# A change to a kernel

A Trainium2 kernel in raw Bass. Each change is traced through the code before it is run; then its result is given, and at the end why.

## The inputs

From the reference program:

~~~python
D_MODEL = 1024
BATCH = 1
SEQ = 1024
DEPTH = 1
MIX_WIDTH = D_MODEL
PLE_DIM = 256
DA_WIDTH = MIX_WIDTH // 2
DA_HEADS = 4
DA_V_DIM = DA_WIDTH // DA_HEADS
DA_HEAD_DIM = DA_V_DIM // 2
ROT_DIM = DA_HEAD_DIM // 4
ROPE_THETA = 500000.0
Q_BLOCK = 128
HG_WIDTH = MIX_WIDTH - DA_WIDTH
HG_HEADS = 4
HG_KEY_DIM = HG_WIDTH // HG_HEADS
HG_VAL_DIM = HG_WIDTH // HG_HEADS
CHUNK = 64
D_FF = 2816
CONV_WIDTH = 3
EPS = 1e-6
IN_SPLIT_SIZES = (
    DA_HEADS * 2 * DA_HEAD_DIM,
    DA_HEADS * 2 * DA_HEAD_DIM,
    DA_HEADS * DA_V_DIM,
    HG_HEADS * HG_KEY_DIM,
    HG_HEADS * HG_KEY_DIM,
    HG_HEADS * HG_KEY_DIM,
    HG_HEADS * HG_VAL_DIM,
    HG_HEADS * HG_VAL_DIM,
)
IN_COLS = sum(IN_SPLIT_SIZES)
IN_SPLIT_POINTS = tuple(int(c) for c in np.cumsum(IN_SPLIT_SIZES)[:-1])
HEAD_DIM = 64
CONV_HEADS = 4
ATTN_HEADS = 8
SGU_HEADS = 4
CONV_W = CONV_HEADS * HEAD_DIM
ATTN_W = ATTN_HEADS * HEAD_DIM
SGU_W = SGU_HEADS * HEAD_DIM
D_MIX = CONV_W + ATTN_W + SGU_W
def setup_inputs(seed=0):
    out = dict(first_inputs(seed))
    for name, value in second_inputs(seed + 1).items():
        if name != "x":
            out[name + "_2"] = value
    return out
def setup_inputs(seed=0):
    import zlib
    import numpy as np
    out = dict(_drawn_inputs(seed))
    spreads = {}
    factors = {'lam_q1': 64.0,
     'hg_lb_gamma': 3.104,
     'ffn_conv_b': 5.149,
     'norm_ple_g': 6.537,
     'q_norm_g_2': 5.144,
     'k_norm_g_2': 7.132,
     'sgu_norm_g_2': 6.376,
     'sgu_b_2': 4.696,
     'norm3_g_2': 36.358}
    for name, (base, spread) in spreads.items():
        noise = np.random.default_rng([zlib.crc32(name.encode()), seed]).standard_normal(out[name].shape)
        drawn = base * np.exp(spread * noise) if base else spread * noise
        out[name] = jnp.asarray(drawn.astype(out[name].dtype))
    for name, factor in factors.items():
        out[name] = (out[name] * factor).astype(out[name].dtype)
    return out
~~~

## The kernel

This version passes the check below. Parts that the changes do not touch are left out, as marked.

~~~python
import itertools
from contextlib import ExitStack
import numpy as np
import concourse.bass as bass
from concourse import mybir
F32 = mybir.dt.float32
F32R = mybir.dt.float32r
I32 = mybir.dt.int32
ALU = mybir.AluOpType
ACT = mybir.ActivationFunctionType
AX_X = mybir.AxisListType.X
P = 128
T = 1024
# ... lines 14 to 19 left out
HEADS = 4
# ... lines 21 to 42 left out
U_DA = 0
U_HG = U_DA + 3 * HEADS
U_OUT = U_HG + 5 * HEADS
# ... lines 46 to 66 left out
SPREAD = tuple(range(N_DA, N_HG + HEADS - 1))
# ... lines 68 to 91 left out
class Plan:
    def __init__(self, turn, n_pairs, depths, prior, orders):
# ... lines 94 to 108 left out
        self.index = {kind: n for n, kind in enumerate(self.kinds)}
        self.depth_of = {m: jj for ms in self.groups for jj, m in enumerate(ms)}
        self.group_of = {m: g for g, ms in enumerate(self.groups) for m in ms}
        self.slot = [[o for first, o in orders if n >= first][-1][n % 4] for n in range(self.entries)]
        self.before = [max([m for m in range(n) if self.slot[m] == self.slot[n]], default=None)
                       for n in range(self.entries)]
# ... lines 115 to 120 left out
        for g, ms in enumerate(self.groups):
# ... lines 122 to 152 left out
        for ms in self.groups:
            for jj, m in enumerate(ms):
# ... lines 155 to 198 left out
def da_fill(h):
    return (U_DA + 3 * h + 4, 3) if h + 1 < HEADS else (U_HG + 1, 2)
# ... lines 201 to 210 left out
def hg_fill(h):
    return (U_HG + 5 * (h + 1), 3)
def hg_slots(h):
    steps = filling(*hg_fill(h), 1)[0]
    counts = (5, 6, 3, 3, 2, 3, 2, 4, 2, 1, 2, 1, 2, 3, 2, 2, 2, 3)
    slots = [[steps.pop(0) for _ in range(n)] for n in counts]
    return slots
def out_fill():
    steps = filling(U_OUT, KT, 1, HEADS, 0, 51)[0]
    counts = (2, 5, 4, 3, 3, 3, 3, 3, 3, 3, 3, 3, 2, 3, 2, 2, 2, 2)
    return [[steps.pop(0) for _ in range(n)] for n in counts]
def out_bank(j, hf):
    return 6 + hf if j % 2 and j < 6 else hf
def out_tail():
    return [filling(U_OUT, KT, 1, HEADS, a, b)[0] for a, b in ((51, 55), (55, 60), (60, 64))]
def sb_fill(p):
    return (U_SB + 3 * (p + 1), 3)
def sb_slots(p):
    n = 2 * NSEG + 2
    if p + 1 == HEADS:
        return filling(*sb_fill(p), n)
    steps = filling(*sb_fill(p), 1)[0]
    counts = [3] * 8 + [2] * 4 + [1] * 4 + [2] * 2 + [1] * 8
    return [[steps.pop(0) for _ in range(m)] for m in counts]
S_SUM = 13
def bass_two_blocks(nc, io):
    ctx = ExitStack()
    with ctx:
        def at(name, cols, off, dt=F32, parts=P):
            shape = [parts, *cols] if isinstance(cols, tuple) else [parts, cols]
            return nc.alloc_sbuf_tensor_at(name, shape, dt, offset=SBUF_BASE + off)
        def sem(name):
            return ctx.enter_context(nc.semaphore(name))
        KB = 1024
        a_hi = at("a_hi", (KT, T), 0, F32R)
        a_lo = at("a_lo", (KT, T), 32 * KB, F32R)
        b_hi = at("b_hi", (KT, T), 64 * KB, F32R)
        b_lo = at("b_lo", (KT, T), 96 * KB, F32R)
        x = at("x", (KT, T), 128 * KB)
        mix = at("mix", (KT, T), 128 * KB)
        w_raw = at("w_raw", (2, T), 160 * KB)
        w_hi = at("w_hi", (2, T), 168 * KB, F32R)
        w_lo = at("w_lo", (2, T), 176 * KB, F32R)
        rstd = at("rstd", T, 184 * KB)
        TMP = 188 * KB
        pad_a = at("pad_a", (2, 1032), TMP)
        sq = at("sq", (2, 1032), TMP)
        c_buf = at("c_buf", T, TMP + 8256)
        ss = at("ss", T, TMP + 8256 + 4096)
        CST = TMP + 8256 + 8192
        ident = at("ident", P, CST)
        cst = at("cst", 104, CST + 512)
        vec = at("vec", NVEC, CST + 928)
        VEC_END = CST + 928 + (4 * NVEC + 31) // 32 * 32
        der = at("der", NDER, VEC_END)
        SM_END = VEC_END + (4 * NDER + 31) // 32 * 32
        rows = at("rows", (2, 16), SM_END)
        dsum = at("dsum", (2, 2, KT), SM_END + 128)
        rsm = at("rsm", P, SM_END + 256)
        guard = at("guard", P, SM_END + 256 + 512)
        one = cst[:, 0:1]
        invf = cst[:, 4:5]
        lower_rows, upper_rows = cst[:, 72:104], cst[:, 56:88]
# ... lines 274 to 280 stand in the diff
        mg_hi = [at(f"mg_hi{k}", T, S0 + o * KB, F32R) for k, o in enumerate((8, 12, 36, 52))]
        mg_lo = [at(f"mg_lo{k}", T, S0 + o * KB, F32R) for k, o in enumerate((4, 32, 48, 24))]
        dq = [at("dq_even", (2, T), S0), at("dq_odd", (2, T), 144 * KB)]
        dqs = [[at(f"dqs{m}_even", T, (152 + 4 * m) * KB, F32R) for m in range(2)],
               [at(f"dqs{m}_odd", T, TMP + 8256 + 4096 * m, F32R) for m in range(2)]]
        dkk = [[at(f"dkk{m}_even", T, S0 + (53 + 4 * m) * KB, F32R) for m in range(2)],
               [at(f"dkk{m}_odd", T, TMP + 4096 * m, F32R) for m in range(2)]]
        dkl = [at("dkl_even", T, S0 + 4 * KB, F32R), at("dkl_odd", T, 148 * KB, F32R)]
        dqz = [at("dqz0", T, S0 + 28 * KB, F32R), at("dqz1", T, S0 + 36 * KB, F32R)]
        dv = at("dv", T, S0 + 8 * KB)
        dvt = at("dvt", (KT, P), S0 + 12 * KB)
        de0 = at("de0", (2, T), S0 + 16 * KB)
        de1 = at("de1", T, S0 + 24 * KB)
        dwt = at("dwt", (2, HALF), S0 + 32 * KB)
        cosm = at("cosm", T, S0 + 40 * KB)
        sinm = at("sinm", T, S0 + 44 * KB)
        ang = at("ang", T, S0 + 49 * KB)
        ang2 = at("ang2", (2, 64), S0 + 53 * KB)
        ang0 = at("ang0", 64, S0 + 53 * KB + 512)
        third_hi = at("third_hi", T, S0 + 24 * KB, F32R)
        third_lo = at("third_lo", T, S0 + 32 * KB, F32R)
        other_q = dvt[:, :, :].rearrange("p c e -> p (c e)")
        posi = at("posi", 64, S0 + 57 * KB, mybir.dt.int32)
        turns_ = at("turns_", (3, 64), S0 + 58 * KB)
        turn_ = [turns_[:, n, :] for n in range(3)]
        hq = [at("hq_even", T, S0), at("hq_odd", T, TMP)]
        hz = [[at("hzf_even", T, S0 + 4 * KB), at("hzb_even", T, S0 + 8 * KB)],
              [at("hzf_odd", T, TMP + 4 * KB), at("hzb_odd", T, TMP + 8256 + 4096)]]
        hv = at("hv", T, S0 + 12 * KB)
        hg = at("hg", T, S0 + 16 * KB)
        hvt = at("hvt", (KT, P), S0 + 20 * KB)
        hk = at("hk", (2, T), S0 + 24 * KB)
        hf_ = at("hf", (2, T), S0 + 32 * KB)
        hqd = at("hqd", (2, T), S0 + 40 * KB)
        hdec = at("hdec", 2 * (T - 8), S0 + 48 * KB)
        hatt = at("hatt", T, S0 + 56 * KB)
        hkd = at("hkd", (KT, P), S0 + 60 * KB)
        hkd_flat = hkd[:, :, :].rearrange("p c e -> p (c e)")
        hmask = at("hmask", (LEVELS, P), TMP + 8256, I32)
        def decays(l):
            if l == 0:
                return hf_, 0
            return hdec, 2 * (T - (T >> (l - 1)))
        def strided(tile, first, *dims):
            whole = tile[:, :, :] if len(tile.shape) == 3 else tile[:, :]
            return bass.AP(tensor=whole.tensor, offset=first, ap=[whole.ap[0], *dims])
        def diagonal(tile, r):
            return tile[:, :].rearrange("p (c t) -> p c t", t=P)[:, :, 32 * r:32 * r + 32]
        def halves(tile, l, first, n):
            hs = 1 << l
            return strided(tile, first, [2 * hs, n // (2 * hs)], [T + hs, 2], [1, hs])
        sk = [at("sk_even", (2, T), S0), at("sk_odd", (2, T), 128 * KB)]
        sv = at("sv", T, S0 + 8 * KB)
        svt = at("svt", (KT, P), S0 + 12 * KB)
        sb = at("sb", (4, HALF), S0 + 16 * KB)
        sa = at("sa", (4, HALF), S0 + 24 * KB)
        srem = at("srem", (2, T + 8), S0 + 32 * KB)
        sw = at("sw", (4, HALF), S0 + 41 * KB)
        swt = at("swt", (4, HALF), S0 + 49 * KB)
        hsm = at("hsm", T // 4, S0 + 57 * KB)
# ... lines 341 to 351 left out
        p_raw = [at(f"p_raw{k}", T, S0 + o * KB) for k, o in enumerate((32, 56))]
        e_hi = at("e_hi", (PT, T), S0 + 40 * KB, F32R)
        e_lo_ = [at(f"e_lo_{k}", T, S0 + o * KB, F32R) for k, o in enumerate((32, 56))]
# ... lines 355 to 359 left out
        class Operands:
            def __init__(self, name, places, squares, ring_at, stage_at, raw_at, sum_at):
                self.comb = [[at(f"{name}_comb{n}{j}", (4, HALF), pl[n] * KB, F32R) for n in range(2)]
                             for j, pl in enumerate(places)]
                self.stage = [at(f"{name}_stage{j}", (4, HALF), pl[1] * KB) for j, pl in enumerate(places)]
                self.lower = [[at(f"{name}_lower{n}{j}", T, pl[2 + n] * KB, F32R) for n in range(2)]
                              for j, pl in enumerate(places)]
                self.first = [[at(f"{name}_first{n}{j}", HALF, pl[4 + n] * KB, F32R) for n in range(2)]
                              for j, pl in enumerate(places)]
                self.square = [at(f"{name}_square{t}", T, squares[t] * KB) for t in range(2)]
                self.ring = [[at(f"{name}_ring{n}{r}", (3, HALF), o[n] * KB, F32R) for n in range(2)]
                             for r, o in enumerate(ring_at)]
                self.wait_ = [at(f"{name}_wait{r}", (3, HALF), o * KB) for r, o in enumerate(stage_at)]
                self.raw = [quarter] + [[at(f"{name}_raw{jj}{i}", HALF, o * KB)[:, :] for i, o in enumerate(os)]
                                        for jj, os in enumerate(raw_at)]
                self.sums = [asum, chunk] + [at(f"{name}_sum{jj}", HALF, o * KB) for jj, o in enumerate(sum_at)]
# ... lines 376 to 397 left out
        def last_first(of):
            if of is of1:
# ... lines 400 to 415 left out
        def banks(a, n=2):
            return ps[:, a:a + n, :].rearrange("p a b -> p (a b)")
        gate_row, conv, upper = banks(5), banks(5), ps[:, 7, :]
# ... lines 419 to 422 left out
        factors = nc.dram_tensor("factors", (len(SPREAD), KT, P), F32, kind="Internal").ap()
# ... lines 424 to 428 left out
        w_split = sem("w_split")
# ... lines 430 to 445 left out
        fac_in = sem("fac_in")
# ... lines 447 to 487 left out
        decayed = sem("decayed")
# ... lines 489 to 539 left out
        f_hi = sem("f_hi")
        f_lo = sem("f_lo")
# ... lines 542 to 550 left out
        sv_ready = sem("sv_ready")
        qk2_ready = sem("qk2_ready")
        g_sq = sem("g_sq")
        g_done = sem("g_done")
        qk_high = sem("qk_high")
        a_free = sem("a_free")
        qk_low = sem("qk_low")
        e_mm = sem("e_mm")
        e_out = sem("e_out")
        block = ctx.enter_context(nc.Block())
        @block.sync
        def _(sp_):
            for k in range(KT):
                sp_.dma_start(x[:, k, :], io["x"][:, k, :]).then_inc(x_in[k], 16)
                if k < 2:
                    sp_.dma_start(w_raw[:, k, :], io["w_mix"][k]).then_inc(w_in[k], 16)
                elif k == 2:
                    sp_.dma_start(ident[:, :], io["ident"]).then_inc(param_in, 16)
            def load_mix(u):
                sp_.wait_ge(w_split, u - 1)
                sp_.dma_start(w_raw[:, u % 2, :], io["w_mix"][u]).then_inc(w_in[u % 2], 16)
            for u in range(2, 5):
                load_mix(u)
            for n, order in enumerate((2, 0, 1)):
                sp_.wait_ge(cs_ready, n + 1)
                sp_.dma_start(rope[order].rearrange("f (b t) -> (f b) t", t=64), turn_[order][:, :]
                              ).then_inc(cs_out, 16)
            sp_.wait_ge(cs_clear, 3)
            sp_.wait_ge(cs_out, 48)
            for n, m, r in ((2, sinm, 0), (0, sinm, 8), (2, sinm, 64), (0, sinm, 72), (1, cosm, 0),
                            (1, cosm, 8), (1, cosm, 64), (1, cosm, 72)):
                sp_.dma_start(m[r:r + 8, :], rope[n]).then_inc(cs_in, 16)
            sp_.wait_ge(acc_free, half_no(U_DA, 1))
            for r in (0, 64):
                sp_.dma_start(ang[r:r + 8, :], dq[0][r + 8:r + 16, 1, :]).then_inc(swapped, 16)
                sp_.dma_start(ang[r + 8:r + 16, :], dq[0][r:r + 8, 1, :]).then_inc(swapped, 16)
            def swap_rows(h, i):
                t = 1 - i
                sp_.wait_ge(acc_free, half_no(U_DA + 3 * h + i, 1))
                if i:
                    sp_.wait_ge(qk_ready, 2 * h + 1)
                elif h > 1:
                    sp_.wait_ge(st_sum, N_DA + h - 1)
                else:
                    sp_.wait_ge(qk_ready, 2)
                for r in (0, 64):
                    sp_.dma_start(ang[r:r + 8, :], dq[h % 2][r + 8:r + 16, t, :]).then_inc(swap_dma, 16)
                    sp_.dma_start(ang[r + 8:r + 16, :], dq[h % 2][r:r + 8, t, :]).then_inc(swap_dma, 16)
            def pad_queries(h):
                sp_.wait_ge(qk_high, 4 * h + 4)
                sp_.wait_ge(scored, 2 * KT * h)
                for m in range(2):
                    r = slice(64 * m, 64 * m + 64)
                    sp_.dma_start(dqz[m][r, :].bitcast(F32), dqs[h % 2][m][r, :].bitcast(F32)).then_inc(z_in, 16)
            def spread_factors(n):
                i = SPREAD.index(n)
                sp_.wait_ge(st_inv, n + 1)
                sp_.dma_start(factors[i], rsm[0:P:16, :]).then_inc(fac_out, 16)
                sp_.wait_ge(fac_out, 16 * (i + 1))
# ... lines 610 to 616 stand in the diff
                load_mix(u)
            for h in range(1, HEADS):
                swap_rows(h, 0)
                load_mix(U_DA + 3 * h + 4)
                if h > 1:
                    spread_factors(N_DA + h - 2)
                swap_rows(h, 1)
                load_mix(U_DA + 3 * h + 5)
                pad_queries(h)
                load_mix(U_DA + 3 * h + 6)
            spread_factors(N_DA + HEADS - 2)
            def weights(name, u0, n, cols=(T, T), first=0, skip=0):
                src = io[name]
                def load(i, s, u):
                    sp_.wait_ge(w_split, u - 1)
                    sp_.dma_start(w_raw[:, s, 0:cols[s]],
                                  src[bass.ds(2 * i + s + skip, 1), :, 0:cols[s]].rearrange("u p n -> (u p) n")
                                  ).then_inc(w_in[s], 16)
                with sp_.Fori(first, n // 2, 1) as i:
                    for s in range(2):
                        load(i, s, u0 + 2 * i + s)
            def load_quarter(ff, name, q, i):
                if q == 0 and i % 2 and ff.turn == 0:
                    sp_.wait_ge(w_split, U_OUT)
                elif q == 0:
                    sp_.wait_ge(w_split, (U_PLE, U_PLE2)[ff.turn] - 1 + i // 2)
                elif i == 0:
                    sp_.wait_ge(s_ready, ff.sum_no["pair", q - 1, E_S2])
                elif i == 1:
                    sp_.wait_ge(s_ready, ff.sum_no["pair", q - 1, E_S4])
                    if q == 1:
                        sp_.wait_ge(e_lo, ff.entry(0, E_A12) + 1)
                elif i == 2:
                    sp_.wait_ge(e_lo, ff.entry(q - 1, E_S3) + 1)
                else:
                    sp_.wait_ge(e_lo, ff.entry(q - 1, E_A22) + 1)
                    sp_.wait_ge(s_ready, ff.sum_no["pair", q - 1, E_S1])
                sp_.dma_start(quarter[i], io[name][2 * q + i // 2, :, i % 2 * HALF:(i % 2 + 1) * HALF]
                              ).then_inc(quarter_in[i], 16)
            for u in range(U_HG + 4, U_OUT):
                if u > U_HG + 5 and (u - U_HG) % 5 == 1:
                    spread_factors(N_HG + (u - U_HG) // 5 - 2)
                load_mix(u)
            for k in range(2 * KT):
                u = U_OUT + k
                sp_.wait_ge(w_split, u - 1)
                sp_.dma_start(w_raw[:, u % 2, 0:HALF], io["w_out"][k]).then_inc(w_in[u % 2], 16)
                if k == 0:
                    spread_factors(N_HG + HEADS - 2)
                if k == 1:
                    sp_.wait_ge(acc_full, half_no(U_OUT - 1, 1))
                if 1 <= k <= KT:
                    sp_.dma_start(xpart[k - 1][:, :], io["x"][:, KORD[k - 1], :]).then_inc(x_in[k - 1], 16)
                if k == 4:
                    load_quarter(FF1, "w_gu", 0, 3)
                    load_quarter(FF1, "w_gu", 0, 1)
            def load_down(ff, of, name, m, i):
                g, jj = ff.group_of[m], ff.depth_of[m]
                q = ff.n_pairs - 1
# ... lines 676 to 735 left out
            def feed_forward_weights(ff, of, first, second, p_name, emb_name, u0):
# ... lines 737 to 762 left out
                for g, ms in enumerate(ff.groups):
                    for at_ in range(7):
                        load_block(ff, of, 7 * g + at_ + 4)
                        i = {0: 3, 2: 0, 3: 2, 5: 1}.get(at_)
                        if i is not None and g + 1 < len(ff.groups):
# ... lines 768 to 776 left out
            def spread_qk_factors(p):
# ... lines 778 to 781 left out
                for t in range(2):
                    for hh in range(2):
                        src = qk_factors[p - 1, :, 2 * t + hh, :].rearrange("(o r) c -> o r c", o=1)
                        sp_.dma_start(spread_qk[64 * hh:64 * hh + 64, t, :].rearrange("p (r c) -> p r c", r=4),
                                      src.to_broadcast([64, 4, T // 4])).then_inc(qk_fac_in, 16)
            for u in range(U_SB, U_OUT2):
# ... lines 788 to 790 left out
                sp_.wait_ge(w_split, u - 1)
# ... lines 792 to 799 left out
        def _(pool):
# ... lines 801 to 809 left out
            def split(u0, n, cols=(T, T)):
                def one_unit(u, s, turn, high_there, calm=None):
                    if not high_there:
# ... lines 813 to 816 left out
                        nc.gpsimd.tensor_tensor(w_hi[:, s, 0:cols[s]], w_raw[:, s, 0:cols[s]],
                                                zero.to_broadcast([P, cols[s]]), ALU.add).then_inc(w_hi_done, 1)
# ... lines 819 to 821 left out
                    nc.gpsimd.tensor_tensor(w_lo[:, s, 0:cols[s]], w_raw[:, s, 0:cols[s]],
                                            w_hi[:, s, 0:cols[s]].bitcast(F32), ALU.subtract).then_inc(w_split, 1)
                if u0 == 0:
                    for u in range(n, U_HG + 5):
# ... lines 826 to 830 left out
            def split_ahead(u):
# ... lines 832 to 834 left out
                nc.gpsimd.tensor_tensor(w_hi[:, s, :], w_raw[:, s, :], zero.to_broadcast([P, T]),
                                        ALU.add).then_inc(w_hi_done, 1)
                pool.wait_ge(w_hi_done, u + 1)
                nc.gpsimd.tensor_tensor(w_lo[:, s, :], w_raw[:, s, :], w_hi[:, s, :].bitcast(F32),
                                        ALU.subtract).then_inc(w_split, 1)
# ... lines 840 to 846 left out
            def lows_and_sums(ff, u0, cols, q):
                for u in range(u0, u0 + KT):
                    s = u % 2
                    pool.wait_ge(w_hi_done, u + 1)
                    nc.gpsimd.tensor_tensor(w_lo[:, s, 0:cols], w_raw[:, s, 0:cols],
                                            w_hi[:, s, 0:cols].bitcast(F32), ALU.subtract).then_inc(w_split, 1)
# ... lines 853 to 861 left out
            def feed_forward(ff, of, u0):
                tt = nc.gpsimd.tensor_tensor
                def unit_low(u):
                    pool.wait_ge(w_hi_done, u + 1)
                    tt(w_lo[:, u % 2, :], w_raw[:, u % 2, :], w_hi[:, u % 2, :].bitcast(F32),
                       ALU.subtract).then_inc(w_split, 1)
# ... lines 868 to 934 left out
                for ms in ff.groups:
                    for lows_of, sums_of in ((E_A22, E_S1), (E_A11, E_S3), (E_S1, E_S2), (E_A12, None),
# ... lines 937 to 939 left out
                        if sums_of is not None:
# ... lines 941 to 946 left out
            def first_low(u, hi, lo):
                pool.wait_ge(w_hi_done, u + 1)
                nc.gpsimd.tensor_tensor(lo, w_raw[:, u % 2, :], hi.bitcast(F32), ALU.subtract).then_inc(w_split, 1)
            pool.wait_ge(w_split, 1)
# ... lines 951 to 956 left out
            pool.wait_ge(w_split, U_OUT)
# ... lines 958 to 969 left out
        def _(pe):
            mm = nc.tensor.matmul
            def k_step(u, hf, k, s, hi, lo, nk, bank=None, free=None, at_=None):
                bank = hf if bank is None else bank
                n = k if at_ is None else at_
                if n == 0 and hf == 0:
                    pe.wait_ge(w_split, u + 1)
                if n == 0 and free is not None:
# ... lines 978 to 988 left out
            def gemm_half(u, hf, s, hi, lo, nk, wait_k=None, first=0, end=None):
                for k in range(first, nk if end is None else end):
# ... lines 991 to 996 left out
            def fill_out(slot):
                for u, hf, k in slot:
# ... lines 999 to 1004 left out
                    if k == 0:
                        if hf == 0:
                            pe.wait_ge(w_split, u + 1)
# ... lines 1008 to 1016 left out
            def gated_half(u, hf, k):
                if k == 0 and hf == 0:
                    pe.wait_ge(w_split, u + 1)
# ... lines 1020 to 1036 left out
            def head_sums(bank=7):
                for g, src in enumerate((c_buf, ss)):
# ... lines 1039 to 1042 left out
            def head_bcast(n):
                pe.wait_ge(st_inv, n + 1)
                for g, bank in enumerate((4, 2)):
                    for r in (0, 2, 1, 3):
                        rows_ = slice(64 * (r // 2), 64 * (r // 2) + 64)
                        for hh in range(2):
                            at_ = 32 * r + 16 * g + 8 * hh
                            last = mm(ps[64 * hh:64 * hh + 64, bank + r // 2, 256 * (r % 2):256 * (r % 2) + 256],
                                      ident[rows_, at_:at_ + 1].to_broadcast([64, 64]), hsm[rows_, :],
                                      start=True, stop=True)
                last.then_inc(st_bc, 1)
            def row_sums(*sources, first=0, more=False):
                for n, src in enumerate(sources):
                    ends = n + 1 == len(sources)
                    for half, ones in enumerate((lower_rows, upper_rows)):
# ... lines 1058 to 1071 left out
            def row_bcast(n, bank, src=rsm):
                pe.wait_ge(st_inv, n + 1)
                for c in (0, 4, 1, 5, 2, 6, 3, 7):
                    rows_ = slice(64 * (c // 4), 64 * (c // 4) + 64)
                    last = mm(ps[:, bank + c // 4, (c % 4) * P:(c % 4 + 1) * P],
                              ident[rows_, 16 * c:16 * c + 1].to_broadcast([64, P]), src[rows_, :],
# ... lines 1078 to 1111 left out
            def downward(ff, of, g, at_):
# ... lines 1113 to 1121 left out
                for jj, m in enumerate(ms):
# ... lines 1123 to 1208 left out
            def first_steps(u, k, free=None):
# ... lines 1210 to 1221 left out
                pe.wait_ge(w_split, u + 1)
# ... lines 1223 to 1249 left out
            pe.wait_ge(w_split, U_DA + 3)
# ... lines 1251 to 1258 left out
            mm(ps[:, 5, 0:2], one[0:64, :].to_broadcast([64, P]), der[0:64, DER["lamp"]:DER["lamp"] + 2],
# ... lines 1260 to 1335 left out
            for h in range(HEADS):
                u = U_HG + 5 * h
# ... lines 1338 to 1348 left out
                transposes(hv, 2, v_tr)
                pe.wait_ge(ksum_ready, h + 1)
                for r in range(4):
                    last = mm(ps[32 * r:32 * r + 32, 6, 0:2 * P], one.to_broadcast([P, 32]), diagonal(hatt, r),
# ... lines 1353 to 1426 left out
            def embedding(n, q0, h0, u0, turn):
                if not turn:
                    pe.wait_ge(e_out, KT + 6)
                for at_, k in enumerate(KFIN):
# ... lines 1431 to 1620 left out
        def _(dve):
# ... lines 1622 to 1638 left out
            def leave_half(u, hf, dst, bank=None):
                dve.wait_ge(acc_full, half_no(u, hf))
                tt(dst[:, hf * HALF:(hf + 1) * HALF], ps[:, hf if bank is None else bank, :], rstd[:, hf * HALF:(hf + 1) * HALF],
                   ALU.mult).then_inc(acc_free, 1)
            def evict(slot, u0, dsts):
                for u, hf in finished(slot):
                    leave_half(u, hf, dsts[u - u0])
# ... lines 1646 to 1667 left out
            def da_guard(h):
                if h:
                    dve.wait_ge(st_sum, N_DA + h)
                sums = dsum[:, h % 2, 0, :].rearrange("p (c o) -> p c o", o=1).to_broadcast([P, KT, 16])
# ... lines 1672 to 1679 left out
            def angles():
# ... lines 1681 to 1684 left out
                for n, off in enumerate((0.0, 0.25)):
# ... lines 1686 to 1689 left out
                both = a.rearrange("p (o t) -> p o t", o=1).to_broadcast([P, 2, 64])
# ... lines 1691 to 1726 left out
            tt(w_lo[:, 0, :], w_raw[:, 0, :], w_hi[:, 0, :].bitcast(F32), ALU.subtract).then_inc(w_split, 1)
# ... lines 1728 to 1741 left out
            def row_max(h, qt, m):
                g = KT * h + qt
                dve.wait_ge(scored, 2 * g + m + 1)
                step(nc.vector.reduce_max(rows[:, m, 0:1], banks(2 + 2 * m), AX_X))
# ... lines 1746 to 1784 left out
            def da_norm(h):
                dve.wait_ge(fac_in, 16 * (h + 1))
                stt(mix[:, h, :], mix[:, h, :], dcol("subln"), spread[:, :], ALU.mult,
                    ALU.mult).then_inc(mix_ready, 1)
            turn_first(1)
            turn_first(0)
            leave_half(U_DA + 2, 0, dv[:, :], 4)
            dve.wait_ge(dve_step, steps[0])
            rotate_first(1)
            rotate_first(0)
            for t in (1, 0):
                for m in range(2):
                    low(0, t, m)
            leave_half(U_DA + 2, 1, dv[:, :], 7)
            bounds()
            leave(U_DA + 3, dq[1][:, 1, :])
            for h in range(HEADS):
                u_next = da_fill(h)[0]
                slots = da_slots(h)
                if h + 1 < HEADS:
                    next_ = [dq[(h + 1) % 2][:, 0, :], dv[:, :], dq[h % 2][:, 1, :] if h + 2 < HEADS else hq[0][:, :]]
                else:
                    next_ = [hz[0][0][:, :], hz[0][1][:, :]]
                for qt in range(KT):
                    if qt:
                        combine(h, qt - 1)
                    row_max(h, qt, 0)
                    row_max(h, qt, 1)
                    if qt == 2 and h:
                        da_root(h - 1)
                    if qt == 3 and h:
                        da_norm(h - 1)
                    if qt == 0 and h:
                        da_inverse(h - 1)
                    if qt:
                        evict(sum(slots[3 * qt - 3:3 * qt], []), u_next, next_)
                    if h + 1 < HEADS:
                        if qt == 1:
                            rotate(h + 1, 1, 0)
                            rotate(h + 1, 1, 1)
                        elif qt == 2:
                            rotate(h + 1, 1, 2)
                        elif qt == 4:
                            for part in range(3):
                                rotate(h + 1, 0, part)
                        elif qt == 5:
                            low(h + 1, 1, 0)
                        elif qt == 6:
                            low(h + 1, 1, 1)
                combine(h, KT - 1)
                da_guard(h)
                evict(sum(slots[3 * KT - 3:3 * KT], []), u_next, next_)
                if h + 1 < HEADS:
                    low(h + 1, 0, 0)
                    low(h + 1, 0, 1)
                evict(sum(slots[3 * KT:], []), u_next, next_)
            def chunks(buf, size):
                return buf.rearrange("p (n t) -> p n t", t=size)
            def hg_norm(h, bank=None):
                if bank is None:
                    dve.wait_ge(fac_in, 16 * (HEADS + h + 1))
# ... lines 1846 to 1852 stand in the diff
                dve.wait_ge(f_hi, F_MIX + k + 1)
                tt(lo[:, :], mix[:, k, :], hi[:, :].bitcast(F32), ALU.subtract).then_inc(f_lo, 1)
            def add_part(slot):
                for u, hf in finished(slot, HEADS):
                    k, c = u - U_OUT, slice(hf * HALF, (hf + 1) * HALF)
                    dve.wait_ge(acc_full, half_no(u, hf))
                    dve.wait_ge(x_in[k], 32)
                    tt(xpart[k][:, c], ps[:, out_bank(k, hf), :], xpart[k][:, c], ALU.add).then_inc(acc_free, 1)
            def weights_low(u):
                dve.wait_ge(w_hi_done, u + 1)
                tt(w_lo[:, u % 2, :], w_raw[:, u % 2, :], w_hi[:, u % 2, :].bitcast(F32),
                   ALU.subtract).then_inc(w_split, 1)
            for h in range(HEADS):
                u = U_HG + 5 * h
                hqh, hzh = hq[h % 2], hz[h % 2]
                o = (h + 1) % 2
                next_ = [hq[o][:, :], hz[o][0][:, :], hz[o][1][:, :]]
                u_next = hg_fill(h)[0]
                slots = hg_slots(h) if h + 1 < HEADS else out_fill()
                def leaves(slot):
                    if h + 1 < HEADS:
                        evict(slot, u_next, next_)
                    else:
                        add_part(slot)
                def decay_pairs(l):
                    src, first = decays(l)
                    dst, to = decays(l + 1)
                    n = T >> (l + 1)
                    step(tt(strided(dst, to, [n, 2], [1, n]), strided(src, first, [2 * n, 2], [2, n]),
                            strided(src, first + 1, [2 * n, 2], [2, n]), ALU.mult))
                if h == 2:
                    for k in range(2):
                        mix_low(k, ma_lo[k], ma_hi[k])
                elif h == 3:
                    mix_low(2, ma_lo[2], ma_hi[2])
                for d in range(2):
                    j = HEADS * d + h
                    dve.wait_ge(sig_done, 4 * h + 2 * d + 2)
                    step(ts(hf_[:, d, :], hf_[:, d, :], dcol("omlb", j), dcol("lb", j), ALU.mult, ALU.add))
                    step(ts(hk[:, d, :], hk[:, d, :], dcol("omlb", j), None, ALU.mult))
# ... lines 1893 to 1900 stand in the diff
                    da_inverse(HEADS - 1)
                    da_root(HEADS - 1)
# ... lines 1903 to 1908 stand in the diff
                if h == 0:
                    da_norm(HEADS - 1)
# ... lines 1911 to 1922 stand in the diff
                    b = slice(32 * r, 32 * r + 32)
                    on = ident[b, b].bitcast(I32).rearrange("p (o t) -> p o t", o=1).to_broadcast([32, KT, 32])
                    ins = nc.vector.copy_predicated(chunks(hatt[b, :], P)[:, :, b], on,
                                                    ps[b, 6, 0:2 * P].rearrange("p (n t) -> p n t", t=32))
                ins.then_inc(att_put, 1)
                dve.wait_ge(q_first, h + 1)
                def decay(l, g):
                    hs, n = 1 << l, HALF >> (l + 1)
                    src, first = decays(l)
                    nb = T >> l
                    at_ = first + g * (nb // 2)
                    k_, q_ = halves(hk, l, g * HALF, HALF), halves(hqd, l, g * HALF, HALF)
                    tt(k_, k_, strided(src, at_ + 1, [2, n], [nb - 1, 2], [0, hs]),
                       ALU.mult).then_inc(k_decayed, 1)
                    tt(q_, q_, strided(src, at_ + nb + 1, [2, n], [-nb - 1, 2], [0, hs]),
                       ALU.mult).then_inc(decayed, 1)
                def put(l, g):
                    i = 15 * h + 1 + 2 * l + g
                    dve.wait_ge(att_put, i - 1 if l or g else i)
                    mask = hmask[:, l, :].rearrange("p (o t) -> p o t", o=1).to_broadcast([P, 4, P])
                    out = hatt[:, g * HALF:(g + 1) * HALF].rearrange("p (c t) -> p c t", t=P)
                    data = ps[:, (4, 2)[l % 2] + g, :].rearrange("p (c t) -> p c t", t=P)
                    nc.vector.copy_predicated(out, mask, data).then_inc(att_put, 1)
                dve.wait_ge(hmask_in, 16)
                for l in range(LEVELS):
                    if l:
                        decay_pairs(l)
                    for g in range(2):
                        i = 2 * l + g
                        dve.wait_ge(lvl_mm, 15 * h + 2 + i)
                        if l:
                            dve.wait_ge(decayed, 14 * h + i - 1)
                        decay(l, g)
                        if i == 2 * LEVELS - 1:
                            leaves(slots[i - 2])
                        put(l, g)
                        if h + 1 == HEADS and i in (4, 8):
# ... lines 1960 to 1966 stand in the diff
                    weights_low(u + 8)
                for d in range(2):
                    n = 2 * h + d
                    dve.wait_ge(kv_mm, n + 1)
                    far, first = decays(LEVELS)
                    order = range(KT) if d == 0 else range(KT - 1, -1, -1)
                    order = list(order)
                    for a, c in zip(order[:-1], order[1:]):
                        kv = ps[:, 4 + a // 4, (a % 4) * P:(a % 4 + 1) * P]
                        dst = hk[:, d, c * P:(c + 1) * P]
                        if a == order[0]:
                            ins = nc.vector.tensor_copy(dst, kv)
                        else:
                            ins = stt(dst, hk[:, d, a * P:(a + 1) * P],
                                      far[:, first + KT * d + a:first + KT * d + a + 1], kv, ALU.mult, ALU.add)
                        if c == order[-1]:
                            ins.then_inc(state_ready, 1)
                        else:
                            step(ins)
                    if d == 0:
                        leaves(slots[2 * LEVELS + 1] + slots[2 * LEVELS + 2])
                leaves(slots[2 * LEVELS + 3])
                if h + 1 < HEADS:
                    weights_low(u + 9)
            tail = out_tail()
            add_part(tail[0])
            row_inverse(N_HG + HEADS - 1, 1.0 / P)
            add_part(tail[1])
            hg_norm(HEADS - 1, 4)
            add_part(tail[2])
            mix_low(KT - 1, mg_lo[3], mg_hi[3])
            def rest(k):
                dve.wait_ge(f_hi, F_MIX2 + k + 1)
                tt(b_lo[:, k, :], mix[:, k, :], b_hi[:, k, :].bitcast(F32), ALU.subtract).then_inc(f_lo, 1)
            def add_to_x(u, k, old=None, bank=0):
                for hf in range(2):
                    c = slice(hf * HALF, (hf + 1) * HALF)
                    dve.wait_ge(acc_full, half_no(u, hf))
                    tt(x[:, k, c], ps[:, bank + hf, :], x[:, k, c] if old is None else old[:, c],
                       ALU.add).then_inc(acc_free, 1)
            def staged(of, jj, gain, part=0):
                k, k4 = jj, jj + KPAIR
                gk, g4 = col(gain, k), col(gain, k4)
                a, b = x[:, k, :], x[:, k4, :]
                t1, t2, t3, t4 = (of.stage[jj][:, COMB[t], :] for t in ("T1", "T2", "T3", "T4"))
                if jj == KPAIR - 1:
                    scaled, t1 = last_first(of)
                    t0 = STAGES * (of is of2) + jj
                    if part < 2:
                        step(ts(scaled, a[:, HALF:T], gk, None, ALU.mult))
                        stt(t1, a[:, 0:HALF], gk, scaled, ALU.mult, ALU.subtract).then_inc(t_stage, 1)
                    if part == 1:
                        return
                    dve.wait_ge(t_stage, t0 + 1)
                    stt(t2, b[:, HALF:T], g4, t1, ALU.mult, ALU.add).then_inc(t_stage, 1)
                    stt(t3, b[:, HALF:T], g4, scaled, ALU.mult, ALU.subtract).then_inc(t_stage, 1)
                    dve.wait_ge(t_stage, t0 + 3)
                    stt(t4, b[:, 0:HALF], g4, t2, ALU.mult, ALU.subtract).then_inc(t_stage, 1)
                    return
                step(ts(t3, a[:, HALF:T], gk, None, ALU.mult))
# ... lines 2027 to 2122 left out
            def downs(ff, of, h, gain):
# ... lines 2124 to 2127 left out
                def add_up(n):
                    if ff.turn == 0 or n < KT - 2:
                        add_square((Q_PLE, Q_3)[ff.turn], n, banks((5, 2)[ff.turn]), [sq[:, r, 0:T] for r in range(2)],
# ... lines 2131 to 2347 left out
            leave_half(U_SB + 2, 0, sv[:, :], 4)
            head_inverse(N_QK)
            dve.wait_ge(st_bc, bc_no(N_QK))
            for t, gain in enumerate((dcol("qn"), col("kn"))):
                stt(sk[0][:, t, :], sk[0][:, t, :], gain, banks(4 - 2 * t), ALU.mult, ALU.mult).then_inc(qk2_ready, 1)
            leave_half(U_SB + 2, 1, sv[:, :])
            dve.wait_ge(x_out, 16 * KT)
            for p in range(HEADS):
# ... lines 2356 to 2361 left out
                for n in range(NSEG + 1):
# ... lines 2363 to 2372 left out
                    if p + 1 < HEADS and n == NSEG - 1:
                        dve.wait_ge(qk_fac_in, 64 * (p + 1))
                        for t, gain in enumerate((dcol("qn"), col("kn"))):
# ... lines 2376 to 2386 left out
            def gate_bias(j):
                dve.wait_ge(gs_mm, j + 1)
                tt(chunks(mix[:, 6 + j, :], P), banks(4 + 2 * j).rearrange("p (n t) -> p n t", t=P),
                   gb[:, j, :].rearrange("p (o t) -> p o t", o=1).to_broadcast([P, KT, P]),
# ... lines 2391 to 2402 left out
            leave_half(U_CV1 + 1, 0, cc[:, 1, :])
            dve.wait_ge(gate_in, 48)
            tt(gw[:, :, :], gw[:, :, :], gmask[:, :].rearrange("p (o t) -> p o t", o=1)
               .to_broadcast([P, 4, P]), ALU.mult).then_inc(gw_ready, 1)
            dve.wait_ge(st_bc, bc_no(N_SG))
            for j in range(2):
                stt(gv[:, j, :], gv[:, j, :], col("sgu_g", j), banks(4 - 2 * j), ALU.mult,
                    ALU.mult).then_inc(gn_ready, 1)
            leave_half(U_CV1 + 1, 1, cc[:, 1, :])
# ... lines 2412 to 2420 left out
            leave_half(U_SU + 1, 0, gu[:, 1, :])
            for k in range(2, KT - 1):
                rest(k)
            leave_half(U_SU + 1, 1, gu[:, 1, :])
# ... lines 2425 to 2460 left out
        def _(act):
# ... lines 2462 to 2486 left out
            def keep_rstd(n, bank=5):
                act.wait_ge(st_bc, bc_no(n))
                av(rstd[:, :], banks(bank), ACT.Copy).then_inc(rstd_ready, 1)
# ... lines 2490 to 2545 left out
            def exps(h, qt, m):
# ... lines 2547 to 2552 left out
                av(de1[:, :] if m else de0[:, g % 2, :], banks(2 + 2 * m), ACT.Exp, scale=0.125,
# ... lines 2554 to 2575 left out
            def value_rows(h):
# ... lines 2577 to 2579 left out
                av(dvt[:, :, :], banks(4).rearrange("p (c e) -> p c e", c=KT), ACT.Copy).then_inc(v_ready, 1)
# ... lines 2581 to 2624 left out
            for h in range(HEADS):
                u = U_HG + 5 * h
# ... lines 2627 to 2636 left out
                av(hvt[:, :, :], banks(2).rearrange("p (c e) -> p c e", c=KT), ACT.Copy).then_inc(v_ready, 1)
# ... lines 2638 to 2653 left out
                for d in range(2):
# ... lines 2655 to 2657 left out
                    av(hkd[:, d:KT - 1 + d, :], banks(2).rearrange("p (c e) -> p c e", c=KT)[:, d:KT - 1 + d, :],
# ... lines 2659 to 2669 left out
                av(mix[:, HEADS + h, :], banks(6), ACT.Copy).then_inc(ho_out, 1)
# ... lines 2671 to 2698 left out
            def output_weights_high(u, cols):
                act.wait_ge(w_split, u)
# ... lines 2701 to 2703 left out
            def combined_high(of, which, jj):
# ... lines 2705 to 2708 left out
                for n, name in enumerate(("T1", "T2", "T3", "T4")):
# ... lines 2710 to 2720 left out
            def entry_high(ff, of, e):
# ... lines 2722 to 2726 left out
                if before is not None:
# ... lines 2728 to 2735 left out
                else:
                    jj = ff.depth_of[q] if what == "down" else 0
                    part = {E_A11: 0, E_A12: 1, E_A22: 3}.get(i)
                    if part is not None:
# ... lines 2740 to 2788 left out
            def feed_forward(ff, of, n_stat, first_part, second_part):
# ... lines 2790 to 2831 left out
                for g, ms in enumerate(ff.groups):
                    for at_, i in enumerate(DORD):
# ... lines 2834 to 2969 left out
            for p in range(HEADS):
                if p == 0:
# ... lines 2972 to 2974 left out
                    av(rstd_f[:, :], banks(2), ACT.Copy).then_inc(xf_ready, 1)
                    head_sqrt(N_QK)
                    act.wait_ge(x_out, 16 * KT)
                for n in range(NSEG + 2):
# ... lines 2979 to 2983 left out
                    if n == 0:
                        act.wait_ge(sv_tr, p + 1)
                        av(svt[:, :, :], banks(6).rearrange("p (c e) -> p c e", c=KT),
# ... lines 2987 to 3012 left out
            for j in range(2):
                act.wait_ge(g_tr, j + 1)
                av(gvt[:, j, :, :], banks(6 - 4 * j).rearrange("p (c e) -> p c e", c=KT),
# ... lines 3016 to 3051 left out
            for n, c in enumerate(pieces):
# ... lines 3053 to 3081 left out
def kernel(**inputs):
# ... lines 3083 to 3085 left out
    def tiles(w, order=None):
        kt, nt = w.shape[0] // P, w.shape[1] // P
        w = w.reshape(kt, P, nt, P).transpose(2, 1, 0, 3).reshape(nt, P, kt * P)
        return w if order is None else w[order]
# ... lines 3090 to 3112 left out
    for j, name in enumerate(("lam_q1", "lam_k1", "lam_q2", "lam_k2")):
# ... lines 3114 to 3149 left out
~~~

## The check

Each version is built for the chip and then run in the instruction-level simulator with its race detector on. The run must end, and the outputs must be finite and agree with the reference within bounds. A version can fail by a data race, a semaphore race, a deadlock, NaN or inf, wrong values, a read of memory that it has not written, or a refusal by the build. The simulator fills memory that was never written with NaN and refuses most reads of bytes that still belong to an earlier tile.

## Change 1, to the kernel above

~~~diff
--- before.py
+++ after.py
@@ -274,7 +274,7 @@
         heads = (cst[:, 24:56], cst[:, 8:40])
         S0 = 64 * KB
         spread = at("spread", T, -15 * KB)
-        spread_g = at("spread_g", T, (64 + 48) * KB)
+        spread_g = [at(f"spread_g{k}", T, o * KB) for k, o in enumerate((-7, -7, 64))]
         xpart = [at(f"part{k}", T, (16 + 4 * k if k < 4 else 32 + 4 * k) * KB) for k in range(KT)]
         ma_hi = [at(f"ma_hi{k}", T, o * KB, F32R) for k, o in enumerate((-15, -11, -7, 64))]
         ma_lo = [at(f"ma_lo{k}", T, (128 + 4 * k) * KB, F32R) for k in range(HEADS)]
@@ -610,7 +610,7 @@
                 sp_.wait_ge(mix_ready, i)
                 if i >= HEADS:
                     sp_.wait_ge(decayed, 14 * (i - HEADS + 1))
-                sp_.dma_start((spread_g if i >= HEADS else spread)[:, :], factors[i].rearrange("(o c) t -> o (c t)", o=1).to_broadcast([P, T])
+                sp_.dma_start((spread_g[i - HEADS] if i >= HEADS else spread)[:, :], factors[i].rearrange("(o c) t -> o (c t)", o=1).to_broadcast([P, T])
                               ).then_inc(fac_in, 16)
             sp_.wait_ge(swap_dma, 64)
             for u in range(5, 7):
@@ -1846,7 +1846,7 @@
                 else:
                     dve.wait_ge(st_bc, bc_no(N_HG + h))
                 step(stt(mix[:, HEADS + h, :], mix[:, HEADS + h, :], col("hgn"),
-                         spread_g[:, :] if bank is None else banks(bank), ALU.mult, ALU.mult))
+                         spread_g[h][:, :] if bank is None else banks(bank), ALU.mult, ALU.mult))
                 dve.wait_ge(silu_done, h + 1)
                 tt(mix[:, HEADS + h, :], mix[:, HEADS + h, :], hg[:, :], ALU.mult).then_inc(mix_ready, 1)
             def mix_low(k, lo, hi):
@@ -1893,8 +1893,9 @@
                     if h:
                         dve.wait_ge(ho_mm, h)
                     ins = tt(hqd[:, 1 - d, :], hqh[:, :], hf_[:, d, :], ALU.mult)
+                    if d == 0:
+                        leave_half(u + 3, 0, hv[:, :])
                 ins.then_inc(q_first, 1)
-                leave_half(u + 3, 0, hv[:, :])
                 step(tt(hatt[:, :], hk[:, 0, :], hk[:, 1, :], ALU.add))
                 tt(hatt[:, :], hatt[:, :], hqh[:, :], ALU.mult).then_inc(ksum_ready, 1)
                 if h == 0:
@@ -1903,6 +1904,9 @@
                 else:
                     row_inverse(N_HG + h - 1, 1.0 / P)
                 leave_half(u + 3, 1, hv[:, :])
+                decay_pairs(0)
+                if 0 < h < HEADS - 1:
+                    weights_low(u + 5)
                 if h + 1 == HEADS:
                     mix_low(3, ma_lo[3], ma_hi[3])
                     mix_low(4, mg_lo[0], mg_hi[0])
@@ -1911,12 +1915,10 @@
                 else:
                     hg_norm(h - 1)
                     dve.wait_ge(mix_ready, HEADS + h)
-                if h + 1 < HEADS:
-                    if h == 0:
-                        dve.wait_ge(w_split, U_HG + 5)
+                if h == 0:
+                    dve.wait_ge(w_split, U_HG + 5)
                     weights_low(u + 5)
                 leave_half(u + 4, 0, hg[:, :])
-                decay_pairs(0)
                 leave_half(u + 4, 1, hg[:, :])
                 dve.wait_ge(lvl_mm, 15 * h + 1)
                 for r in range(4):
@@ -1960,7 +1962,7 @@
                             mix_low(4 + i // 4, mg_lo[i // 4], mg_hi[i // 4])
                         if i and i != 2 * LEVELS - 2:
                             leaves(slots[i - 1])
-                        if h + 1 < HEADS and i in (2, 8):
+                        if h + 1 < HEADS and i in (1, 8):
                             weights_low(u + 6 + i // 6)
                 leaves(slots[2 * LEVELS - 1] + slots[2 * LEVELS])
                 if h + 1 < HEADS:
~~~

### Trace

1. The hunks, in the diff's order.
   - Hunk 1: `spread_g` becomes three [128, 1024] fp32 tiles at offsets -7, -7 and 64 KB. It was one tile at 112 KB.
   - Hunk 2: the factor DMA writes `spread_g[i - HEADS]`.
   - Hunk 3: `hg_norm(h)` reads `spread_g[h]`.
   - Hunk 4: `leave_half(u + 3, 0, hv)` moves between the two `d` trips, before the last `hqd` write and its `q_first`.
   - Hunk 5: `decay_pairs(0)` moves up to just after `leave_half(u + 3, 1, ...)`. For h = 1 and 2, `weights_low(u + 5)` moves up with it.
   - Hunk 6: h = 0 keeps its `w_split` wait and `weights_low(u + 5)` in the old place. The old `decay_pairs(0)` goes.
   - Hunk 7: `weights_low(u + 6)` runs at i = 1 instead of i = 2; the i = 8 call stays.

2. Are the indices legal? `SPREAD` is `range(N_DA, N_HG + HEADS - 1)`, seven entries if N_HG follows the four DA entries, as `fac_in` counts of `16 * (HEADS + h + 1)` imply. The HG entries are i = 4, 5, 6, so `i - HEADS` is 0, 1, 2. `hg_norm` uses the spread for h = 0, 1, 2; head 3 is called with bank 4 and never evaluates `spread_g[3]`, because the conditional expression picks `banks(bank)`. Indices agree.

3. Why does `decay_pairs(0)` need the move of `spread_g`? The old address 112 KB is S0 + 48 KB, which is `hdec`. `decay_pairs(0)` writes `hdec` from 0, 2 × 512 floats, 4 KB. With the old tile this could overwrite the factors before `hg_norm(h - 1)`, or be overwritten by their DMA. The new addresses avoid `hdec`. Its source `hf_` is complete once both `d` trips are done; the previous head's `far` readers of `hdec` are earlier on the same Vector queue, with stepped or counted instructions between. No fault comes from this address.

4. Does the early `hv` eviction block? For h = 0 it waits for `acc_full` of unit U_HG + 3, half 0, before `q_first`. The printed Tensor lines do not show that unit depending on `q_first`; the lines that order it are left out. The destination `hv` is last read by the previous head's `transposes(hv, 2, v_tr)`, well before that head's end. No printed line contradicts it.

5. Does the earlier `weights_low(u + 5)` overwrite live weights? Slot (u + 5) % 2 held unit u + 3. `leave_half(u + 3, 1, ...)` has waited for `acc_full` of that unit's second half, so its matmuls are done. `weights_low` itself waits `w_hi_done >= u + 6`. For h = 1, u + 5 = U_HG + 10, and its load is issued before the factor call at U_HG + 11. That is safe, and it blocks on nothing later.

6. Does `weights_low(u + 6)` at i = 1 deadlock? For h = 1 the unit is U_HG + 11, and Sync first runs `spread_factors(N_HG + 0)`. That needs `st_inv` N_HG + 1 (from `row_inverse(N_HG)`, earlier in h = 1), `mix_ready >= 4` and `decayed >= 14`. All come before i = 1 of head 1. Its slot held u + 4, which `leave_half(u + 4, 1, hg)` has drained. For h = 2 the needs are `mix_ready >= 5` (from `hg_norm(0)` in h = 1) and `decayed >= 28`, also met. No cycle shows.

7. Who shares -7 KB? `ma_hi[2]` does. `spread_g[0]` is read by `hg_norm(0)` in h = 1, and the DMA of i = 5 waits `mix_ready >= 5`, which that norm's final instruction raises. So tiles 0 and 1 take turns safely. `ma_hi[2]` is consumed by `mix_low(2, ...)` at the start of h = 3, after `hg_norm(1)` in h = 2. The Scalar line that writes it is left out, so whether it waits for that norm cannot be closed here.

8. Who shares 64 KB? Among the tiles used in these heads, `hq_even` (S0 = 64 KB) and `ma_hi[3]`, whose list is `(-15, -11, -7, 64)`. Head 2 reads `hq[0]` for `hqd` and `hatt`, before its decays. The DMA of i = 6 waits `decayed >= 42`, so `hq_even` is dead on the printed uses.

9. Is `ma_hi[3]` dead or unborn while `spread_g[2]` is in use? The Vector order in h = 3 is: `row_inverse(N_HG + 2, ...)`, `leave_half(u + 3, 1, ...)`, `decay_pairs(0)`, `mix_low(3, ma_lo[3], ma_hi[3])`, `mix_low(4, ...)`, then `hg_norm(2)`. `mix_low(3)` waits `f_hi >= F_MIX + 4`, so `ma_hi[3]` has already been written at 64 KB, and its `tt` reads those bytes. Only later does `hg_norm(2)` wait `fac_in >= 112` and read `spread_g[2]` from the same 4 KB.

10. What holds the DMA of i = 6 back until `mix_low(3)` has read? Its waits are `st_inv >= N_HG + 3`, its own `fac_out`, `mix_ready >= 6` and `decayed >= 42`. `mix_ready` 6 comes from `hg_norm(1)` in h = 2; `decayed` 42 from the end of head 2's decays; `st_inv` follows from the row inverse that precedes `mix_low(3)`. None is raised by or after `mix_low(3)`. The DMA write of 64 KB is therefore unordered with the Vector read of `ma_hi[3]`. The Trainium skill's architecture overview says engines run in parallel unless a semaphore stands between them, and that unsynced access to the same memory is a hazard.

11. Does either order rescue the values? If the DMA lands after the high part is written, it destroys `ma_hi[3]`, the high half of mix block 3 that the output projection still needs. If it could land first, the Scalar write would replace the factors before `hg_norm(2)` reads them. Both contents are wanted at overlapping times, so wrong numbers would follow as well.

12. Ranking. The unordered DMA write against the `ma_hi[3]` read rests on printed waits and holds on every schedule. Wrong values would appear only in the outputs, after the race detector has met the overlap in head 3. The -7 KB question stays open and is weaker. The forecast is a data race at 64 KB.

Verdict before the run: it fails with a data race (chance of passing: 5 in 100).

### Result

The version failed with a data race.

~~~text
RaceCondition: Single-core race (core 0)
WRITE(spread_g2_74) without proper synchronization with prior op READ(ma_hi3_86) which is DVE instruction #647, but this WRITE is only synchronized with DVE instructions through #644. The current op is SDMA packets on HWDGE queue of SP (qSPDynamicHW) engines 0,1,2,3,4,5,6,7,8,9,10,11,12,13,14,15 (#100 on engine 0).
Prior Instruction I-19889 : DVE TensorTensor wait:S[f_hi]>=4 out=[dt.float32r@ma_lo3_90_set:[[1024, 128], [1, 1024]]] in=[dt.float32@mix_54_set+3072:[[8192, 128], [1, 1024]], dt.float32@ma_hi3_86_set:[[1024, 128], [1, 1024]]] op=AluOpType.subtract  update:S[f_lo]++1
Current Instruction I-463 :  SP DMACopy wait:S[decayed]>=42 out=[dt.float32@spread_g2_74_set:[[1024, 128], [1, 1024]]] in=[dt.float32@factors_set+6144:[[0, 128], [1, 1024]]] queue=qSPDynamicHW mode=Copy oob_is_err=True cce_op=AluOpType.bypass single_packet=False ant_dge_precooked=True  update:S[fac_in]+=16
~~~

## Trying a fix

Step 10 found it: `spread_g2` is written after `decayed` 42, synchronized only through DVE #644, while #647 reads `ma_hi3` at 64 KB. Step 11 rules out a wait alone. The tile needs dead bytes: 116 KB, the half of `hdec` that `decay_pairs(0)` leaves untouched.

~~~diff
--- before.py
+++ after.py
@@ -275,5 +275,5 @@
         S0 = 64 * KB
         spread = at("spread", T, -15 * KB)
-        spread_g = [at(f"spread_g{k}", T, o * KB) for k, o in enumerate((-7, -7, 64))]
+        spread_g = [at(f"spread_g{k}", T, o * KB) for k, o in enumerate((-7, -7, 116))]
         xpart = [at(f"part{k}", T, (16 + 4 * k if k < 4 else 32 + 4 * k) * KB) for k in range(KT)]
         ma_hi = [at(f"ma_hi{k}", T, o * KB, F32R) for k, o in enumerate((-15, -11, -7, 64))]
~~~

`decay_pairs(0)` fills floats 0 to 1023 of `hdec`, 112 to 116 KB; the new tile ends at 120 KB, where `hatt` begins. Head 2's `far` reads precede the row inverse behind `st_inv`, and `decay_pairs(1)` follows `hg_norm(2)`. `mg_hi3` takes 116 KB only for the last mix block. The waits are unchanged, so no new cycle arises. A left-out user of upper `hdec`, or a later fault hidden so far, remains a small risk. Chance of passing: 90 in 100.

The patched version passed the check.

The run confirms that nothing the check sees conflicts with the factors at 116 KB; the patched version was not run on a chip. The patch cures the fault: factors and `ma_hi[3]` no longer share bytes, and no order is added. It gives up only the 64 KB address and keeps every move. That `st_inv` covers head 2's `far` reads rests partly on left-out lines. Moving `ma_hi[3]` to free bytes instead was not tried.

## Why change 1 failed

The deciding rule comes from the message and the code: a write must be ordered after every earlier read of its bytes. Before the change, the factors at 112 KB shared no bytes with `ma_hi[3]`, and `decay_pairs(0)` came after the norm.

A chip would likely be harmed too, since the output projection likely still needs the high part (not run). The skill's overview calls unsynchronised access to the same memory a real hazard.

The trace in hindsight. Steps 9 and 10 decided it, and they hold.

Steps 4 and 7 stopped at left-out Tensor and Scalar lines. Step 11 relied on left-out projection lines for the later use of the high half. The patched version keeps both tiles at -7 KB, the early `hv` eviction, `decay_pairs(0)` in its early place in every head and the `weights_low` at i = 1, so the checker accepts them there; that settles nothing about a chip.

To carry over. When a buffer is moved onto an address that another tile uses, compare both lifetimes: check that the new writer is ordered after every earlier read and write of the other tile, and, where the other tile is written after the new one, that the other tile's writer is ordered after every read and write of the new tile. The order may come from a wait that the last reader raises, from one that a later instruction ordered after that reader raises, or through a chain of such waits; the patch relies on `st_inv` in this way for head 2's `far` reads.
